# A change to a kernel

A Trainium2 kernel in raw Bass. Each change is traced through the code before it is run; then its result is given, and at the end why.

## The inputs

From the reference program:

~~~python
D_MODEL = 1024
BATCH = 1
SEQ = 1024
DEPTH = 1
GRID_W = 64
CTX_LEN = 256
N_MIXERS = 4
D_MIX = D_MODEL
D_GROUP = D_MIX // N_MIXERS
CHUNK = 64
SHORT_CONV = 3
N_DIR = 2
EPS = 1e-6
N_MOD = 6
GLA_HEADS = 4
GLA_DK = D_GROUP // (2 * GLA_HEADS)
GLA_DV = D_GROUP // GLA_HEADS
GLA_RANK = 16
GLA_TAU = 16.0
HY_ORDER = 2
HY_EMB = 33
HY_BANDS = (HY_EMB - 1) // 2
HY_FILTER_HIDDEN = 64
HY_DECAY_TARGET = 1e-2
HY_FAST_DECAY = 0.3
HY_SLOW_DECAY = 1.5
MB_HEADS = 4
MB_HEADDIM = D_GROUP // MB_HEADS
MB_STATE = 128
MB_GROUPS = 2
MB_CONV_CH = D_GROUP + 2 * MB_GROUPS * MB_STATE
DN_HEADS = 4
DN_DK = D_GROUP // DN_HEADS
DN_DV = D_GROUP // DN_HEADS
N_EXPERTS = 16
EC_CAPACITY = 2
D_EXPERT = 1024
GLA_COLS = 2 * GLA_HEADS * GLA_DK + 2 * D_GROUP + N_DIR * GLA_RANK
HY_COLS = (HY_ORDER + 1) * D_GROUP
MB_COLS = D_GROUP + MB_CONV_CH + N_DIR * MB_HEADS
DN_COLS = 4 * D_GROUP + 2 * N_DIR * DN_HEADS
D_IN_PROJ = GLA_COLS + HY_COLS + MB_COLS + DN_COLS
F32 = jnp.float32
~~~

The reference program's inputs, by name, type and shape:

~~~text
x: float32 [1, 1024, 1024]
c: float32 [1, 1024]
ctx: float32 [1, 256, 1024]
c_ctx: float32 [1024]
w_mod: float32 [1, 1024, 6144]
b_mod: float32 [1, 6144]
norm_g: float32 [1, 4, 1024]
w_in: float32 [1, 1024, 3640]
w_out: float32 [1, 1024, 1024]
gla_w2: float32 [1, 2, 16, 128]
gla_b: float32 [1, 2, 128]
gla_norm: float32 [1, 256]
hy_conv_w: float32 [1, 3, 768]
hy_conv_b: float32 [1, 768]
hy_w1: float32 [1, 33, 64]
hy_b1: float32 [1, 64]
hy_w2: float32 [1, 64, 64]
hy_b2: float32 [1, 64]
hy_w3: float32 [1, 64, 64]
hy_b3: float32 [1, 64]
hy_w4: float32 [1, 64, 1024]
hy_freq: float32 [1, 3, 64]
hy_d: float32 [1, 2, 256]
mb_conv_w: float32 [1, 3, 768]
mb_conv_b: float32 [1, 768]
mb_a_log: float32 [1, 2, 4]
mb_dt_bias: float32 [1, 2, 4]
mb_d: float32 [1, 4]
mb_norm: float32 [1, 256]
dn_conv_w: float32 [1, 3, 768]
dn_a_log: float32 [1, 2, 4]
dn_dt_bias: float32 [1, 2, 4]
dn_norm: float32 [1, 256]
moe_router: float32 [1, 1024, 16]
moe_w_gate: float32 [1, 16, 1024, 1024]
moe_w_up: float32 [1, 16, 1024, 1024]
moe_w_down: float32 [1, 16, 1024, 1024]
~~~

## The kernel

This version passes the check below. Parts that the changes do not touch are left out, as marked.

~~~python
import math
from collections import namedtuple
from contextlib import contextmanager
import numpy as np
import concourse.bass as bass
from concourse import mybir
F32 = mybir.dt.float32
F32R = mybir.dt.float32r
U32 = mybir.dt.uint32
ACT = mybir.ActivationFunctionType
ALU = mybir.AluOpType
AX = mybir.AxisListType
P = 128
D = 1024
KD = D // P
SEQ, CTX = 1024, 256
TOK = SEQ + CTX
CT, LT = CTX // P, SEQ // P
# ... lines 19 to 32 left out
NE = 16
# ... lines 34 to 36 left out
BANK = 512
# ... lines 38 to 45 left out
    low = (j <= c).astype(f)
# ... lines 47 to 64 left out
        offs, at = {}, 0
# ... lines 66 to 71 left out
BASE = SEQ // CLASSES
BT = BASE // P
def class_tokens(t):
    return CLASSES * P * (t % BT) + t // BT
BY_CLASS = np.concatenate([np.arange(r, SEQ, CLASSES) for r in range(CLASSES)])
# ... lines 77 to 79 left out
    half = np.stack([np.cos(th * (n + 0.5)), np.sin(th * (n + 0.5))]).astype(np.float32)[:, BY_CLASS]
    m = 4 * np.arange(BASE, dtype=np.float64)[:, None]
    taps = np.stack([np.stack([f(th * (m + at)) for at in (0, 2)]) for f in (np.cos, np.sin)]).astype(np.float32)
    turn = np.stack([np.cos(th[0]), np.sin(th[0]), -np.sin(th[0])]).astype(np.float32).reshape(3, BT, P)
# ... lines 84 to 95 left out
    (tab, _), (gla_tab, _) = tables()
    half, half_t, taps, turn = dft_tables()
# ... lines 98 to 100 left out
    def __init__(self, nc, at, end=SBUF_END):
        self.nc, self.at, self.end = nc, at, end
    def take(self, name, shape, dtype=F32):
        n = int(np.prod(shape[1:])) * 4
        t = self.nc.alloc_sbuf_tensor_at(name, list(shape), dtype, offset=self.at)
        self.at += (n + 31) // 32 * 32
        assert self.at <= self.end, (name, self.at, self.end)
        return t
# ... lines 109 to 137 left out
STAGES = []
@contextmanager
def Stage(nc, name, sems):
# ... lines 141 to 144 left out
    if not STAGES:
        STAGES.append(nc.alloc_semaphore("stage_ended"))
# ... lines 147 to 149 left out
        n, _, ring = n.partition("*")
# ... lines 151 to 153 left out
    block = Programs(nc, STAGES[0], 5 * (len(STAGES) - 1))
# ... lines 155 to 158 left out
def keep_busy(nc, S, bank, count):
    for _ in range(count):
        nc.tensor.matmul(S.ps[:, bank, 0:256], S.t("ident"), S.tab[:, 0:256], start=True, stop=True)
XB, PIECE_K = 10, 2
# ... lines 163 to 169 left out
        xt = [(plan if b >= 6 else over).take(f"x_tile{b}", [P, D]) for b in range(XB)]
        low = Plan(nc, S.yT_at, S.hT_at)
# ... lines 172 to 174 left out
        ss = low.take("x_sum", [P, T, 3])
# ... lines 176 to 320 left out
            def turn(t):
                pe.wait_ge(s.xs_done, t + 1)
                if t >= 2:
                    pe.wait_ge(s.evac_a, t - 1)
                    pe.wait_ge(s.evac_v, t - 1)
                for k in range(KD):
                    last = nc.tensor.transpose(S.ps[:, 6 * (t % 2) + k // 4, (k % 4) * P:(k % 4 + 1) * P],
                                               xn[t % 2][:, k::KD], S.t("ident"))
                last.then_inc(s.tr, 1)
# ... lines 330 to 352 left out
                    nc.tensor.transpose(S.ps[:, 7, 0:72], prow[:, :], S.t("ident")[0:72, 0:72]).then_inc(s.pcols_t, 1)
# ... lines 354 to 393 left out
def project_conv(nc, S, A, name, blocks, plan, norm, side, ctx=True, weights=None, later=False, part=None, ring=None, w=None, w_low=None,
                 act_at=None):
# ... lines 396 to 411 left out
        turned = {i: sum(len(groups[j]) for j in toks if j < i) + sum(n for j, n in side.extra.items() if j <= i)
                  for i in toks}
        side.first = {j: turned[j - 1] + len(groups[j - 1]) for j in side.extra}
        side.base = base
        @s.block.sync
        def _(sp):
            side.load(s, sp)
# ... lines 419 to 421 left out
        def _(pool):
            for b in range(2):
                last = nc.gpsimd.memset(line[b][:, 0:1], 0.0)
                last = nc.gpsimd.memset(line[b][:, 257:259], 0.0)
                last = nc.gpsimd.memset(line[b][:, 1283:1284], 0.0)
            last.then_inc(s.zeroed, 1)
# ... lines 428 to 673 left out
    def __init__(self, nc, S, o, gate, weight, gate_first, out, sq, stat, colmajor, banks, extra=None,
                 ready=False):
        self.ready = ready
        self.nc, self.S, self.o, self.gate, self.gate_first, self.out = nc, S, o, gate, gate_first, out
        self.w = weight
        self.sq, self.st, self.colmajor, self.banks, self.extra = sq, stat, colmajor, banks, extra
        self.held = {bank: g + 1 for g, bank in enumerate(banks)}
    def act(self, s, act):
        nc, st = self.nc, self.st
# ... lines 683 to 687 left out
        S = self.S
# ... lines 689 to 700 left out
        nc, o, sq, st, gate = self.nc, self.o, self.sq, self.st, self.gate
# ... lines 702 to 724 left out
        S = self.S
# ... lines 726 to 757 left out
    high = lambda k, x: h_high[k].rearrange("p a b -> p (a b)")[:, x.start - CTX:x.stop - CTX]
# ... lines 759 to 768 left out
        low = Plan(nc, S.yT_at, S.hT_at)
# ... lines 770 to 809 left out
        def _(pool):
            nc.gpsimd.memset(lr[32:33, :], 1.0).then_inc(s.ones, 1)
            pool.wait_ge(s.ones, 1)
            nc.gpsimd.memset(w2[:, :, :], 0.0).then_inc(s.w2, 1)
            pool.wait_ge(s.w_hi, 1)
            nc.gpsimd.tensor_tensor(S.w_low[:, :, 0:P], S.w[:, :, 0:P], cm_hi[0][:, :, :].bitcast(F32), ALU.subtract
                                    ).then_inc(s.w_lo_p, 1)
            for k in range(4, KD):
                pool.wait_ge(s.full_v, KD + k + 1)
                low_half(nc.gpsimd, k, HALVES[1]).then_inc(s.lo_p, 1)
# ... lines 820 to 1057 left out
            ch(nc.vector.tensor_scalar(mrow[:, 0, :], mrow[:, 0, :], S.t("ident")[0:4, 1:2], None, ALU.add))
            nc.vector.tensor_tensor(mrow[:, 0, :], mrow[:, 0, :], mrow[:, 1, :], ALU.mult).then_inc(s.rows_done, 1)
    plan.at = mark
    with Stage(nc, "gla_s", "cum exps prep_v prep_p attn masked o kv s_use s_ch o_out cleared split moved chain") as s:
        ex = [plan.take(f"gla_exp{b}", [P, 258]) for b in range(3)]
# ... lines 1063 to 1071 left out
        low = Plan(nc, S.yT_at, S.yT_at + 2 * SEQ * 4)
# ... lines 1073 to 1077 left out
        def _(sp):
            for k in range(1, 5):
                sp.dma_start(S.mb_high[k].bitcast(F32), h_high[k].bitcast(F32)).then_inc(s.moved, 16)
            load_weights(sp, S, A, MB0, MB_COLS - 8)
            sp.wait_ge(s.moved, 16 * 4)
# ... lines 1083 to 1202 left out
            def take(m):
                _, st, d, t = U[m]
                dve.wait_ge(s.o, m + 1 - NX)
                add_output(nc, dve, s, S.ps[:, 4 + m % 2, 0:DG], o, st, d, t, s.o_out)
# ... lines 1207 to 1218 left out
    first = st < T - st + 1
# ... lines 1220 to 1236 left out
        self.nc, self.S, self.dt, self.ga, self.cu, self.eu = nc, S, dt, ga, cu, eu
# ... lines 1238 to 1262 left out
        nc, ab = self.nc, self.abs
# ... lines 1264 to 1296 left out
    xt = plan.take("mb_x", [P, T, DG])
# ... lines 1298 to 1313 left out
    blocks = []
# ... lines 1315 to 1317 left out
        blocks.append(dict(col=256 + b * P, tap=24 + b, step=6, bias=42 + b, silu=True, colmajor=True, cm=cm, tok=tok,
                           latents=b >= 4))
    for b in range(2):
        blocks.append(dict(col=b * P, plain=True, colmajor=True, cm=None, tok=z[:, :, b * P:(b + 1) * P], latents=True))
    project_conv(nc, S, A, "mb_c", blocks, Plan(nc, small, small + 4 * 5152), norm, gates, part=S.mb_high, ring=ring,
                 w=S.w, w_low=S.w_low, act_at=S.stage_at + 3 * T * DG * 4)
    plan.at = mark
# ... lines 1325 to 1479 left out
    S.mb_y = nc.alloc_sbuf_tensor_at("mb_y", [P, 2, SEQ], F32, offset=S.stage_at + T * DG * 4)
# ... lines 1481 to 1488 left out
def deltanet(nc, S, A, norm):
# ... lines 1490 to 1506 left out
    blocks = []
    for b in range(6):
        tok = (qt, kt, vt)[b // 2][:, :, (b % 2) * P:(b % 2 + 1) * P]
        blocks.append(dict(col=b * P, tap=48 + b, step=6, bias=None, silu=True, colmajor=False, cm=None, tok=tok,
                           latents=b < 2))
# ... lines 1512 to 1515 left out
    low = Plan(nc, S.w_at, S.stage_at)
# ... lines 1517 to 1539 left out
        _, st, d, _ = U[n]
# ... lines 1541 to 1550 left out
        _, st, d, _ = U[n]
        at = st // 4 * P * 1024 + blocks_at(st, d) * 1024
# ... lines 1553 to 1564 left out
        at = st // 4 * P * 1024 + blocks_at(st, d) * 1024
# ... lines 1566 to 1583 left out
    def substitute(ops, ch, first=0, end=DB - 1):
# ... lines 1585 to 1605 left out
            def store(n):
                b = n % DN_RING
                sp.wait_ge(s.mt, n + 1)
                if n < NX:
                    sp.dma_start(A["dn_ma"][n, :, 0:512], MA[b][:, 0, :, :].rearrange("p h c -> p (h c)")
                                 ).then_inc(ma_st[b], 16)
                    return
                sp.wait_ge(s.at, lat(n))
                sp.dma_start(A["dn_ma"][n], MA[b][:, :, :, :].rearrange("p a h c -> p (a h c)")).then_inc(ma_st[b], 16)
            def blocks(n):
                sp.wait_ge(s.mt, n + 1)
                store_blocks(sp, n, MA[n % DN_RING], ma_st[n % DN_RING])
# ... lines 1618 to 1657 left out
                    last = nc.tensor.transpose(S.ps[:, 6, p * P:(p + 1) * P], Kb[n % 2][:, p * P:(p + 1) * P], S.t("ident"))
# ... lines 1659 to 1757 left out
            def turned(n):
                dve.wait_ge(s.kbt, n + 1)
                nc.vector.tensor_copy(KbT[n % 2][:, :, :].rearrange("p a c -> p (a c)"), S.ps[:, 6, 0:DG]).then_inc(s.kbc, 1)
# ... lines 1761 to 1802 left out
    with Stage(nc, "dn_s", "p5 p_sb pd tb dt rhs y yc z zc dz x tr wt ws vn qo ke kv s_new av o_out zero taken sub d_st chain "
# ... lines 1804 to 1852 left out
        def _(pool):
            pc = Chain(pool, s.pchain)
            for g in (1, 2):
                if g > 1:
                    pool.wait_ge(s.d_st, 16 * (g - 1))
                pc(clear(nc.gpsimd, pc))
                pool.wait_ge(g_in, gathered(g))
                take_blocks(nc.gpsimd).then_inc(s.taken, 1)
                pool.wait_ge(s.taken, g)
                substitute(nc.gpsimd, pc).then_inc(s.sub, 1)
        @s.block.tensor
        def _(pe):
            def p5(st, d):
# ... lines 1866 to 1873 left out
                D = (B1, B2)[d][i]
# ... lines 1875 to 1878 left out
            def pd(st, d):
# ... lines 1880 to 1884 left out
                D = (B2, B1)[d][i]
# ... lines 1886 to 2047 left out
        def _(dve):
# ... lines 2049 to 2053 left out
            def turned(st, d):
                n, t, b, i = unit(st, d)
                dve.wait_ge(bd_in[i], 64 * (st // 2 + 1))
                nc.vector.transpose(flat(B2[i]), flat(B1[i])).then_inc(s.tb, 1)
# ... lines 2058 to 2134 left out
    S.norm_end, S.hy_w = og_end, hy_w
# ... lines 2136 to 2138 left out
def gate_product(nc, S, out, t):
    c0, half = (CT + t) * P, slice(t % 2 * P, t % 2 * P + P)
    for k in range(KD):
        high, low = S.dn_high[k][:, t // 2, half], S.h_low[:, k, c0:c0 + P]
        nc.tensor.matmul(out, high, S.dn_wg_high[:, k, :], start=(k == 0), stop=False)
        nc.tensor.matmul(out, low, S.dn_wg_high[:, k, :], start=False, stop=False)
        last = nc.tensor.matmul(out, high, S.dn_wg_low[:, k, :], start=False, stop=(k == KD - 1))
    return last
class DeltaGates(Side):
# ... lines 2148 to 2150 left out
        self.nc, self.S, self.A, self.qt, self.kt, self.qT, self.kT = nc, S, A, qt, kt, qT, kT
# ... lines 2152 to 2155 left out
        self.ss = small.take("dn_norms", [P, 3, T + LT, HEADS])
# ... lines 2157 to 2170 left out
    def start_act(self, s, act):
        nc, ab = self.nc, self.abs
# ... lines 2173 to 2191 left out
    def unit_rows(self, ch, x, at, n, done):
        nc, ss = self.nc, self.ss
# ... lines 2194 to 2197 left out
    def k_squares(self, s, dve, ch, b):
        nc, half = self.nc, self.kt[:, :, b * P:(b + 1) * P]
# ... lines 2200 to 2202 left out
    def dve(self, s, dve, ch, i):
        nc, eu, be, ss = self.nc, self.eu, self.be, self.ss
# ... lines 2205 to 2232 left out
    def act(self, s, act, i):
        nc, ss = self.nc, self.ss
# ... lines 2235 to 2246 left out
    def pe(self, s, pe, i):
        nc, S, ident = self.nc, self.S, self.S.t("ident")
# ... lines 2249 to 2300 left out
class FilterLayers(Side):
# ... lines 2302 to 2305 left out
        self.nc, self.A, self.at = nc, A, plan.at
# ... lines 2307 to 2316 left out
        self.end = plan.at
# ... lines 2318 to 2344 left out
    def taps(self, n):
        bank = 6 - 2 * (n % 2)
        for q in range(2):
            r, lt = self.rows(q), self.order[n]
# ... lines 2349 to 2385 left out
def hyena(nc, S, A, norm):
    plan = Plan(nc, S.stage_at)
    v = plan.take("hy_v", [P, LT, DG])
    x1 = plan.take("hy_x1", [P, LT, DG])
    mark = plan.at
    blocks = []
# ... lines 2392 to 2394 left out
        blocks.append(dict(col=b * P, tap=b, step=6, bias=18 + b, silu=False, colmajor=False, cm=cm, tok=tok,
                           by_class=True))
    side = FilterLayers(nc, A, Plan(nc, S.norm_end))
    side.ps = S.ps
# ... lines 2399 to 2402 left out
    side.order = ORDER_T
# ... lines 2404 to 2407 left out
    low = Plan(nc, S.hT_at, S.stage_at)
    taps = low.take("hy_taps", [P, LT, 2, 2, DG])
    fwd = low.take("hy_fwd", [P, 2, LT, BASE])
# ... lines 2411 to 2414 left out
    high = plan.at
# ... lines 2416 to 2425 left out
    fwd_in, y_back = nc.alloc_semaphore("hy_fwd_in"), nc.alloc_semaphore("hy_y_back")
    w_out_in = nc.alloc_semaphore("out_w_in")
    S.w_out = Plan(nc, S.hT_at + KD * D * 4, S.stage_at).take("w_out", [P, KD, D])
# ... lines 2429 to 2431 left out
    with Stage(nc, "hy_f", "tables turn_in d_in centre conv_1 conv_2 x2 taps tapped first skipped mixed even odd copied turned added_even "
# ... lines 2433 to 2441 left out
        turn = plan.take("hy_turn", [P, 3, BT])
# ... lines 2443 to 2457 left out
        def _(pe):
# ... lines 2459 to 2465 left out
            def even(b):
# ... lines 2467 to 2558 left out
        def _(act):
            last = blocks[-1]
            at = last["tap"] + last["step"]
            nc.scalar.activation(conv[:, LAT_AT:1283], line[:, LAT_AT:1283], ACT.Identity,
                                 bias=S.pcols[:, last["bias"]:last["bias"] + 1], scale=S.pcols[:, at:at + 1]).then_inc(s.centre, 1)
# ... lines 2564 to 2566 left out
            for b in range(BT):
# ... lines 2568 to 2576 left out
                for j, w in enumerate((2, 2, 1, 1)):
                    last = nc.scalar.activation(tu[:, j, :], S.ps[:, 4 + j, :], ACT.Copy, scale=turn[:, w, b:b + 1])
                last.then_inc(s.turned, 1)
# ... lines 2580 to 2596 stand in the diff
        p2 = plan.take("hy_p2", [P, CLASSES, 2, P])
        ab = plan.take("hy_ab", [P, 2, 2, P])
        cd = plan.take("hy_cd", [P, 2, 2, P])
        ev = plan.take("hy_odd", [P, 2, 2, P])
# ... lines 2601 to 2607 stand in the diff
                sp.dma_start(inv[:, q, :, :], A["dft_inv"][q].rearrange("(t p) k -> p t k", p=P)).then_inc(s.tab, 16)
            sp.wait_ge(s.fwd, 4 * BT - 2)
            load_out(sp, 0)
            sp.wait_ge(w_out_in, 32)
            sp.wait_ge(y_back, 16 * len(KEPT))
        @s.block.tensor
        def _(pe):
# ... lines 2615 to 2623 left out
            def inverse(u):
# ... lines 2625 to 2632 left out
                for r in range(CLASSES):
                    bank, at = 4 + r // 2, (r % 2) * 256
                    first, end = b == 0 and r % 2 == 0, b == BT - 1 and r % 2 == 1
                    if o == 0:
                        for h in range(2):
                            nt = BT * r + h
                            for q in range(2):
                                last = nc.tensor.matmul(S.ps[:, bank, at + h * P:at + h * P + P],
                                                        inv[:, q, b, nt * P:(nt + 1) * P], W[:, g, b, r, q, :],
                                                        start=first and h == q == 0, stop=end and h == q == 1)
                    else:
                        for q in range(2):
                            last = nc.tensor.matmul(S.ps[:, bank, at:at + BASE], W[:, g, b, r, q, :],
                                                    inv[:, q, b, r * BASE:(r + 1) * BASE],
# ... lines 2647 to 2683 stand in the diff
            def put(j):
                act.wait_ge(s.part, j + 1)
                nc.scalar.activation(S.part[j][:, :], S.ps[:, 6:8, :].rearrange("p a b -> p (a b)"), ACT.Copy).then_inc(s.put, 1)
            for u, o, g, b in UNITS:
                if u >= 2:
                    act.wait_ge(s.odd_half, u - 1)
                if u:
# ... lines 2691 to 2716 stand in the diff
                u, o, g, b = UNITS[u]
                dve.wait_ge(s.even, u + 1)
                if u >= 2:
                    dve.wait_ge(s.fwd, u - 1)
# ... lines 2721 to 2774 left out
    SPENT.extend([fwd_in, win_in, y_back, w_out_in] + S.hy_w)
HALF_AT = 32
KEPT = (0, 1, 4, 5)
PART = (1, 3, 5, 7)
def project_out(nc, S, A):
# ... lines 2780 to 2804 stand in the diff
        def tile_cols(x, t):
            return x[:, :, t * P:(t + 1) * P]
        @s.block.sync
        def _(sp):
            sp.dma_start(rt[:, :, :], A["moe_router"][0].rearrange("(k p) n -> p k n", p=P)).then_inc(s.r_in, 16)
            for j in range(2):
                sp.dma_start(rr[KD * j:KD * j + KD, :], A["rows"][1 + j, :].rearrange("(k p) -> k p", p=P)).then_inc(s.rr_in, 16)
# ... lines 2812 to 2816 left out
            for t in range(LT + 1):
# ... lines 2818 to 2821 left out
                if t >= 1:
# ... lines 2823 to 2825 left out
                    if u < ADDED:
                        sp.wait_ge(s.x1d, u + 1)
                        sp.dma_start(A["out"][0, u * P:(u + 1) * P, :], x1[:, u, :]).then_inc(S.x_out, 16)
            for b in range(2):
                sp.wait_ge(s.h2s[b], 16 * LT // 2)
# ... lines 2831 to 2851 stand in the diff
                pe.wait_ge(s.ht_v, t)
            for k in range(KD):
                if k == 0 and t == LT - 1:
                    pe.wait_ge(s.x1h, 1)
                elif k == 0 or k == KD // 2 and t == LT - 1:
                    pe.wait_ge(s.x1d, t + 1)
                last = nc.tensor.transpose(S.ps[:, 4 + k // 4, (k % 4) * P:(k % 4 + 1) * P],
                                           x1[:, t, k * P:(k + 1) * P], S.t("ident"))
                if k % 4 == 3:
                    last.then_inc(s.tr, 1)
        def router(pe, t):
            if t >= 1:
                pe.wait_ge(s.lgd, t)
            else:
                pe.wait_ge(s.shifted, 1)
            for k in range(KD):
                if k % 4 == 0:
                    pe.wait_ge((s.ht_a, s.ht_v)[k // 4], t + 1)
                last = nc.tensor.matmul(S.ps[:, 6, 0:NE], hT[:, k, :], rs[:, 0, k, :], start=(k == 0), stop=(k == KD - 1))
            last.then_inc(s.lg, 1)
        def turned(pe, t):
            pe.wait_ge(s.af, t + 1)
# ... lines 2874 to 2927 stand in the diff
            nc.scalar.activation(st[:, t, 1:2], st[:, t, 0:1], ACT.Sqrt, bias=S.eps[:, 0:1], scale=1.0 / D
                                 ).then_inc(s.rt, 1)
        def square_x(act, t):
            act.wait_ge(s.x1d, t + 1)
            nc.scalar.activation(S.junk[:, :], x1[:, t, :], ACT.Square, accum_out=st[:, t, 3:4]).then_inc(s.ss2, 1)
            act.wait_ge(s.ss2, t + 1)
            nc.scalar.activation(st[:, t, 4:5], st[:, t, 3:4], ACT.Sqrt, bias=S.eps[:, 0:1], scale=1.0 / D
                                 ).then_inc(s.rt2, 1)
# ... lines 2936 to 2969 stand in the diff
            for x in sm:
                ch(nc.vector.memset(x[:, NE:HALF_AT], 0.0))
# ... lines 2972 to 2980 stand in the diff
            dve.wait_ge(s.r_in, 16)
            for j in range(2):
                nc.vector.tensor_tensor(rs[:, j, :, :], rt[:, :, :], rc[:, j, :].unsqueeze(2).to_broadcast([P, KD, NE]), ALU.mult
                                        ).then_inc(s.rs, 1)
            dve.wait_ge(s.rows_in, 48)
            def logits(u):
                dve.wait_ge(s.lg, u + 1)
                nc.vector.scalar_tensor_tensor(lt[u % 2][:, :], S.ps[:, 6, 0:NE], st[:, u, 2:3], cb[:, :], ALU.mult, ALU.add
                                               ).then_inc(s.lgd, 1)
                dve.wait_ge(s.lgd, u + 1)
                nc.vector.tensor_reduce(st[:, u, 6:7], lt[u % 2][:, :], AX.X, ALU.max, negate=True).then_inc(s.mx, 1)
# ... lines 2992 to 2998 stand in the diff
                nc.vector.tensor_copy(hT[:, 4:8, :], S.ps[:, 5, :].rearrange("p (k c) -> p k c", c=P)
                                      ).then_inc(s.ht_v, 1)
            def store(u):
                dve.wait_ge(s.at, u + 1)
                h, c = HALF_AT * (u // 4), u % 4 * P
                nc.vector.tensor_copy(affT[h:h + HALF_AT, c:c + P], S.ps[h:h + HALF_AT, 7, 0:P]).then_inc(s.at_o, 1)
            def normed(t):
                dve.wait_ge(s.rt2, t + 1)
                ch(nc.vector.reciprocal(st[:, t, 2:3], st[:, t, 4:5]))
                if t >= 2:
                    dve.wait_ge(s.h2s[t % 2], 16 * (t // 2))
# ... lines 3010 to 3038 stand in the diff
                    c = slice(h * 512, h * 512 + 512)
                    nc.vector.scalar_tensor_tensor(tm[t % 2][:, c], S.ps[:, 2 * (t % 2) + h, :], st[:, t, 2:3], rows[:, 0, c],
                                                   ALU.mult, ALU.mult).then_inc(s.y_sc, 1)
# ... lines 3042 to 3059 stand in the diff
def piece_at(q):
    if q < 8:
# ... lines 3062 to 3071 left out
def experts(nc, S, A):
    N = NE * PIECES
    plan = Plan(nc, S.moe_at, S.raw_at)
    wh = [plan.take(f"w_hi{i}", [P, 2048], F32R) for i in range(RING)]
    wl = [plan.take(f"w_lo{i}", [P, 2048], F32R) for i in range(RING)]
# ... lines 3077 to 3085 left out
    high = Plan(nc, S.raw_at + EARLY * 8192, S.x1_at)
# ... lines 3087 to 3094 left out
    cut = early.take("top_join", [P, 4, NE])
    last = Plan(nc, S.moe_at)
    S.m = [last.take(f"moe_rows{t}", [P, D]) for t in range(LT)]
    S.g = last.take("gate_row", [P, D])
    S.m_in = [nc.alloc_semaphore(f"fin_m_in{t}") for t in range(LT)]
    S.g_in = nc.alloc_semaphore("fin_g_in")
    S.fin_at = last.at
    flat = lambda x: x[:, :, :].rearrange("p k c -> p (k c)")
    two = lambda b: S.ps[:, b:b + 2, :].rearrange("p a b -> p (a b)")
    with Stage(nc, "moe", "chain picked turned cols hi lo used xtr xh_done xl_done sg hid atr ah al y half") as s:
        @s.block.sync
        def _(sp):
            for q in range(N):
                if q >= RAW:
                    sp.wait_ge(s.lo, q - RAW + 1)
                load_piece(sp, S, A, q)
            sp.wait_ge(S.y_added, NE * 16 + 16)
            for t in range(LT):
                sp.dma_start(S.m[t][:, :], A["moe_sum"][t * P:(t + 1) * P, :]).then_inc(S.m_in[t], 16)
                if t == 0:
                    sp.dma_start(S.g[:, :], A["rows"][3, :].partition_broadcast(P)).then_inc(S.g_in, 16)
# ... lines 3116 to 3143 left out
                last = nc.tensor.transpose(S.ps[:, k // 4, (k % 4) * P:(k % 4 + 1) * P], xs[:, k::KD], S.t("ident"))
# ... lines 3145 to 3149 left out
                last = nc.tensor.transpose(S.ps[:, k // 4, (k % 4) * P:(k % 4 + 1) * P], a[:, k::KD], S.t("ident"))
            last.then_inc(s.atr, 1)
        def product(pe, q, h, l, bank, halves=(0, 1), done=s.used):
# ... lines 3153 to 3162 left out
        def _(pe):
            pe.wait_ge(s.picked, 1)
            first = slice(0, NE)
            for b, (x, half) in enumerate(((val, first), (back, second), (idf, first), (idf, second))):
                last = nc.tensor.transpose(S.ps[:, b, 0:NE], x[half, :], S.t("ident")[half, half])
# ... lines 3168 to 3324 left out
    st = plan.take("moe_stats", [P, LT, 3])
    with Stage(nc, "fin", "ss rt chain sc out st st_sum") as s:
        @s.block.sync
        def _(sp):
            for t in range(ADDED, LT - 1):
                sp.wait_ge(s.out, t + 1 - ADDED)
                sp.dma_start(A["out"][0, t * P:(t + 1) * P, :], m[t][:, :]).then_inc(s.st, 16)
            for h in range(2):
                sp.wait_ge(s.out, LT - ADDED + h)
                c = slice(h * 512, h * 512 + 512)
                sp.dma_start(A["out"][0, (LT - 1) * P:, c], m[LT - 1][:, c]).then_inc(s.st, 16)
            sp.wait_ge(s.st, 16 * (LT - ADDED) + 16)
        @s.block.gpsimd
        def _(pool):
            pool.wait_ge(S.x_out, 16 * ADDED)
            for t in range(ADDED):
                pool.wait_ge(s.sc, t + 1)
                pool.dma_start(A["out"][0, t * P:(t + 1) * P, :], m[t][:, :], accum_op=ALU.add).then_inc(s.st_sum, 16)
            pool.wait_ge(s.st_sum, 16 * ADDED)
        @s.block.scalar
        def _(act):
            for t in range(LT):
                act.wait_ge(S.m_in[t], 16)
                if t:
                    act.wait_ge(s.ss, t)
                nc.scalar.activation(sq[:, :], m[t][:, :], ACT.Square, accum_out=st[:, t, 0:1]).then_inc(s.ss, 1)
                act.wait_ge(s.ss, t + 1)
                nc.scalar.activation(st[:, t, 1:2], st[:, t, 0:1], ACT.Sqrt, bias=S.eps[:, 0:1], scale=1.0 / D
                                     ).then_inc(s.rt, 1)
# ... lines 3354 to 3375 left out
def program(nc, A):
    S = Store()
    SPENT.clear()
    STAGES.clear()
    (tab, S.off), (gla_tab, S.goff) = tables()
    S.gn = gla_tab.shape[1]
    plan = Plan(nc, SBUF0)
    S.tab = plan.take("tables", [P, tab.shape[1]])
    S.spare_at = plan.at
    plan.at += 8192
    S.pcols = plan.take("param_cols", [P, 69])
    S.norm_cols = plan.take("norm_cols", [P, 3, 2])
# ... lines 3388 to 3436 left out
    def t(name):
        o, n = S.off[name]
        return S.tab[:, o:o + n]
    S.t = t
    with nc.psum_tensor("ps", [P, 8, BANK], F32) as ps, nc.semaphore("w_ready") as w_ready, nc.semaphore("w_first") as w_first, \
            nc.semaphore("xs_in") as xs_in, nc.semaphore("y_added") as y_added, nc.semaphore("x_out") as x_out, \
            nc.semaphore("raw_in0") as raw_in0, nc.semaphore("raw_in1") as raw_in1, \
            nc.semaphore("raw_in2") as raw_in2, nc.semaphore("raw_in3") as raw_in3, \
            nc.semaphore("raw_in4") as raw_in4, nc.semaphore("raw_in5") as raw_in5:
# ... lines 3446 to 3450 left out
            def _(dve):
                nc.vector.memset(S.eps[:, :], EPS)
                nc.vector.memset(S.eps64[:, :], EPS * HV)
                nc.vector.memset(S.one[:, :], 1.0)
                nc.vector.memset(S.zero[:, :], 0.0)
                nc.vector.memset(S.ones[:, :], 1.0)
# ... lines 3457 to 3466 left out
            def _(sp):
                sp.wait_ge(S.w_ready, S.w_count)
# ... lines 3469 to 3476 left out
def declare(nc, arrays):
    A = {n: nc.dram_tensor("in_" + n, a.shape, F32, kind="ExternalInput").ap() for n, a in arrays.items()}
    A["rows"] = nc.dram_tensor("rows", (4, D), F32, kind="Internal").ap()
# ... lines 3480 to 3496 left out
~~~

## The check

Each version is built for the chip and then run in the instruction-level simulator with its race detector on. The run must end, and the outputs must be finite and agree with the reference within bounds. A version can fail by a data race, a semaphore race, a deadlock, NaN or inf, wrong values, a read of memory that it has not written, or a refusal by the build. The simulator fills memory that was never written with NaN and refuses most reads of bytes that still belong to an earlier tile.

## Change 1, to the kernel above

~~~diff
--- before.py
+++ after.py
@@ -2580,17 +2580,10 @@
     low = Plan(nc, S.hT_at, S.stage_at)
     inv = low.take("hy_inv", [P, 2, BT, SEQ])
     assert low.at <= S.hT_at + KD * D * 4
-    S.w_out_low = nc.alloc_sbuf_tensor_at("w_out_lo", [P, KD, D], F32R, offset=S.hT_at + KD * D * 4)
-    S.y_low = nc.alloc_sbuf_tensor_at("yT_lo", [P, KD, SEQ], F32R, offset=S.yT_at)
-    S.w_out_rest = nc.alloc_sbuf_tensor_at("w_out_hi_rest", [P, 4, D], F32R, offset=low.at)
-    assert low.at + 4 * D * 4 == S.hT_at + KD * D * 4
-    wo, wl, wh, yl = S.w_out, S.w_out_low, S.w_out_rest, S.y_low
-    yh = [nc.alloc_sbuf_tensor_at(f"yT_hi_part{j}", [P, 4, P], F32R, offset=S.stage_at - (4 - j) * 2048)
-          for j in range(len(PART))]
     S.part = [nc.alloc_sbuf_tensor_at(f"y_part{j}", [P, D], F32, offset=at)
               for j, at in enumerate((SBUF_END - 8288, SBUF_END - 4192, S.spare_at, S.spare_at + 4096))]
     plan = Plan(nc, high)
-    with Stage(nc, "hy_d", "tab fwd even odd_half ab x p yc pq w inv z fin w_hi w_lo y_hi y_lo part put") as s:
+    with Stage(nc, "hy_d", "tab fwd even odd_half ab x p yc pq w inv z fin part put") as s:
         W = plan.take("hy_w", [P, 2, BT, CLASSES, 2, P])
         X = plan.take("hy_x", [P, CLASSES, 2, P])
         p1 = plan.take("hy_p1", [P, CLASSES, 2, P])
@@ -2601,7 +2594,6 @@
         X8 = X[:, :, :, :].rearrange("p s q c -> p (s q) c")
         assert plan.at <= SBUF_END - 8288
         UNITS = [(u, u // (2 * BT), u // BT % 2, u % BT) for u in range(4 * BT)]
-        tile_of = lambda x, t: x[:, 4:8, t * P:(t + 1) * P]
         @s.block.sync
         def _(sp):
             for q in range(2):
@@ -2647,37 +2639,38 @@
                                                     start=first and q == 0, stop=end and q == 1)
                     if end:
                         last.then_inc(s.inv, 1)
-            def part(j):
-                pe.wait_ge(s.w_lo, 4)
-                pe.wait_ge(s.y_lo, j + 1)
-                if j:
+            def part(j, first, end):
+                if j and first == 4:
                     pe.wait_ge(s.put, j)
-                y_low = tile_of(yl, PART[j])
-                for k in range(4):
+                for k in range(first, end):
                     for h in range(2):
-                        out, c = S.ps[:, 6 + h, :], slice(h * 512, h * 512 + 512)
-                        nc.tensor.matmul(out, yh[j][:, k, :], wh[:, k, c], start=(k == 0), stop=False)
-                        nc.tensor.matmul(out, yh[j][:, k, :], wl[:, 4 + k, c], start=False, stop=False)
-                        last = nc.tensor.matmul(out, y_low[:, k, :], wh[:, k, c], start=False, stop=(k == 3))
-                last.then_inc(s.part, 1)
+                        last = nc.tensor.matmul(S.ps[:, 6 + h, :], S.yT[:, k, PART[j] * P:PART[j] * P + P],
+                                                S.w_out[:, k, h * 512:h * 512 + 512], start=(k == 4), stop=(k == 7))
+                if end == 8:
+                    last.then_inc(s.part, 1)
+            pe.wait_ge(w_out_in, 16)
+            pe.wait_ge(y_back, 16 * len(KEPT))
+            part(0, 4, 5)
             spectrum(2)
+            part(0, 5, 8)
             spectrum(3)
             pe.wait_ge(s.tab, 32)
             inverse(0)
+            part(1, 4, 5)
             inverse(1)
-            part(0)
+            part(1, 5, 8)
             inverse(2)
             spectrum(4)
             spectrum(5)
             inverse(3)
-            part(1)
+            part(2, 4, 8)
             inverse(4)
             spectrum(6)
             spectrum(7)
             inverse(5)
-            part(2)
+            part(3, 4, 6)
             inverse(6)
-            part(3)
+            part(3, 6, 8)
             inverse(7)
         @s.block.scalar
         def _(act):
@@ -2691,26 +2684,13 @@
                     act.wait_ge(s.ab, u)
                 nc.scalar.activation(ev[:, :, :, :].rearrange("p r q c -> p (r q c)"), S.ps[:, 2 * (u % 2) + 1, :], ACT.Copy
                                      ).then_inc(s.even, 1)
-                if u == 0:
-                    act.wait_ge(w_out_in, 16)
-                    for k in range(4):
-                        nc.scalar.activation(wh[:, k, :], wo[:, 4 + k, :], ACT.Copy).then_inc(s.w_hi, 1)
-                if u == 1:
-                    act.wait_ge(y_back, 16 * len(KEPT))
-                    for j, t in enumerate(PART):
-                        nc.scalar.activation(yh[j][:, :, :], tile_of(S.yT, t), ACT.Copy).then_inc(s.y_hi, 1)
-                if u in (3, 5):
-                    put(u // 2 - 1)
-            put(2)
+                if u == 2:
+                    put(0)
+                if u == 3:
+                    put(1)
+                if u == 5:
+                    put(2)
             put(3)
-        @s.block.gpsimd
-        def _(pool):
-            for k in range(4):
-                pool.wait_ge(s.w_hi, k + 1)
-                nc.gpsimd.tensor_tensor(wl[:, 4 + k, :], wo[:, 4 + k, :], wh[:, k, :], ALU.subtract).then_inc(s.w_lo, 1)
-            for j, t in enumerate(PART):
-                pool.wait_ge(s.y_hi, j + 1)
-                nc.gpsimd.tensor_tensor(tile_of(yl, t), tile_of(S.yT, t), yh[j][:, :, :], ALU.subtract).then_inc(s.y_lo, 1)
         @s.block.vector
         def _(dve):
             def unit(u):
@@ -2780,25 +2760,29 @@
     wo = S.w_out
     low = Plan(nc, S.hT_at, S.hT_at + KD * D * 4)
     rows = low.take("row_broadcasts", [P, 3, D])
-    yh = [low.take("yT_hi0", [P, KD, P], F32R)]
-    yl, wl = S.y_low, S.w_out_low
+    xt = [low.take(f"res_x{b}", [P, D]) for b in range(2)]
+    tm = [low.take(f"res_tmp{b}", [P, D]) for b in range(2)]
+    y_high = [low.take("yT_hi0", [P, KD, P], F32R)]
+    yl = nc.alloc_sbuf_tensor_at("yT_lo", [P, KD, SEQ], F32R, offset=S.yT_at)
+    wl = nc.alloc_sbuf_tensor_at("w_out_lo", [P, KD, D], F32R, offset=S.hT_at + KD * D * 4)
     low = Plan(nc, S.hT_at + 2 * KD * D * 4)
     h2 = [low.take(f"h2_{b}", [P, D]) for b in range(2)]
     hT = low.take("h2T", [P, KD, P])
     st = low.take("out_stats", [P, LT, 8])
-    w_first = low.take("w_out_hi_first", [P, 4, D], F32R)
-    wh = [w_first[:, k, :] for k in range(4)] + [S.w_out_rest[:, k, :] for k in range(4)]
-    xt = [low.take(f"res_x{b}", [P, D]) for b in range(2)]
-    tm = [low.take(f"res_tmp{b}", [P, D]) for b in range(2)]
-    yh.append(low.take("yT_hi1", [P, KD, P], F32R))
+    wh = low.take("w_out_hi", [P, KD, D], F32R)
+    y_high.append(low.take("yT_hi1", [P, KD, P], F32R))
     rt = low.take("router", [P, KD, NE])
-    sm = [low.take(f"aff{b}", [P, HALF_AT]) for b in range(2)]
+    sm = [low.take(f"aff{b}", [P, HALF_AT]) for b in range(4)]
     rr = low.take("row_blocks", [2 * KD, P])
     rc = low.take("row_cols", [P, 2, KD])
     rs = low.take("router_scaled", [P, 2, KD, NE])
     cb = low.take("router_shift", [P, NE])
     lt = [low.take(f"logits{b}", [P, NE]) for b in range(2)]
     x1, affT = S.x1, S.affT
+    half = [nc.alloc_sbuf_tensor_at(f"yT_hi_half{j}", [P, 4, P], F32R, offset=at)
+            for j, at in enumerate((S.x1_at + 6 * D * 4, S.x1_at + 6 * D * 4 + 2048, low.at))]
+    assert low.at + 2048 <= S.x1_at - 8192
+    yh = [half[(0, 1, 0, 2)[PART.index(t)]] if t in PART else y_high[t // 2 % 2] for t in range(LT)]
     with Stage(nc, "out", "rows_in r_in x_in*2 y ss rt y_sc x1d ss2 rt2 h2m h2d h2s*2 tr ht_a ht_v lg mx ex af at at_o "
                           "chain zero zst yh yl wh wl rr_in rr_t rc rs shift shifted x1h lgd h2l joined") as s:
         cut = lambda t: slice(0, 4 if t in PART else KD)
@@ -2831,21 +2815,26 @@
             sp.wait_ge(s.zst, 16 * LT)
         @s.block.gpsimd
         def _(pool):
-            for t in range(LT):
-                if t + 1 < LT:
-                    pool.wait_ge(s.yl, t + 1)
-                    pool.wait_ge(s.yh, t + 2)
-                    k = cut(t + 1)
-                    nc.gpsimd.tensor_tensor(tile_cols(yl, t + 1)[:, k, :], tile_cols(S.yT, t + 1)[:, k, :],
-                                            yh[(t + 1) % 2][:, k, :], ALU.subtract).then_inc(s.yl, 1)
-                if t == LT - 1:
-                    break
-                pool.wait_ge(s.y_sc, t + 1)
-                pool.wait_ge(s.x_in[t % 2], 16 * (t // 2 + 1))
-                nc.gpsimd.tensor_tensor(x1[:, t, :], tm[t % 2][:, :], xt[t % 2][:, :], ALU.add).then_inc(s.x1d, 1)
+            def lower(t):
+                pool.wait_ge(s.yl, t)
+                pool.wait_ge(s.yh, t + 1)
+                k = cut(t)
+                nc.gpsimd.tensor_tensor(tile_cols(yl, t)[:, k, :], tile_cols(S.yT, t)[:, k, :], yh[t][:, k, :],
+                                        ALU.subtract).then_inc(s.yl, 1)
+            def shifted(t):
                 pool.wait_ge(s.rows_in, 48)
                 pool.wait_ge(s.h2m, t + 1)
                 nc.gpsimd.tensor_tensor(h2[t % 2][:, :], h2[t % 2][:, :], rows[:, 2, :], ALU.add).then_inc(s.h2d, 1)
+            lower(1)
+            for t in range(LT):
+                if t + 2 < LT:
+                    lower(t + 2)
+                if t < LT - 1:
+                    pool.wait_ge(s.y_sc, t + 1)
+                    pool.wait_ge(s.x_in[t % 2], 16 * (t // 2 + 1))
+                    nc.gpsimd.tensor_tensor(x1[:, t, :], tm[t % 2][:, :], xt[t % 2][:, :], ALU.add).then_inc(s.x1d, 1)
+                if t >= 1:
+                    shifted(t - 1)
         def turn_rows(pe, t):
             if t >= 1:
                 pe.wait_ge(s.ht_a, t)
@@ -2874,54 +2863,59 @@
             if t >= 1:
                 pe.wait_ge(s.at_o, t)
             h = HALF_AT * (t // 4)
-            nc.tensor.matmul(S.ps[h:h + HALF_AT, 7, 0:P], sm[t % 2][:, :], S.t("ident"), start=True, stop=True).then_inc(s.at, 1)
-        def order(t):
-            return (0, 1, 2, 3) if t in PART else (4, 5, 6, 7, 0, 1, 2, 3)
+            nc.tensor.matmul(S.ps[h:h + HALF_AT, 7, 0:P], sm[t % 4][:, :], S.t("ident"), start=True, stop=True).then_inc(s.at, 1)
+        def blocks(t):
+            return range(4 if t in PART else KD)
         def product(t, h, k):
             out, c = S.ps[:, 2 * (t % 2) + h, :], slice(h * 512, (h + 1) * 512)
-            nc.tensor.matmul(out, yh[t % 2][:, k, :], wh[k][:, c], start=(k == order(t)[0]), stop=False)
-            nc.tensor.matmul(out, yh[t % 2][:, k, :], wl[:, k, c], start=False, stop=False)
-            return nc.tensor.matmul(out, yl[:, k, t * P:(t + 1) * P], wh[k][:, c], start=False, stop=(k == order(t)[-1]))
+            nc.tensor.matmul(out, yh[t][:, k, :], wh[:, k, c], start=(k == 0), stop=False)
+            nc.tensor.matmul(out, yh[t][:, k, :], wl[:, k, c], start=False, stop=False)
+            return nc.tensor.matmul(out, yl[:, k, t * P:(t + 1) * P], wh[:, k, c], start=False, stop=(k == blocks(t)[-1]))
         @s.block.tensor
         def _(pe):
-            pe.wait_ge(s.rr_in, 32)
-            nc.tensor.transpose(S.ps[:, 7, 0:2 * KD], rr[:, :], S.t("ident")[0:2 * KD, 0:2 * KD]).then_inc(s.rr_t, 1)
-            keep_busy(nc, S, 6, 4)
+            keep_busy(nc, S, 6, 6)
             pe.wait_ge(s.yl, 1)
-            for k in order(0):
-                if k < 4:
-                    pe.wait_ge(s.wl, k + 1)
+            for k in range(KD):
+                pe.wait_ge(s.wl, k + 1)
                 for h in range(2):
                     last = product(0, h, k)
             last.then_inc(s.y, 1)
-            pe.wait_ge(s.rs, 2)
-            for k in range(KD):
-                last = nc.tensor.matmul(S.ps[:, 6, 0:NE], S.ones[:, :], rs[:, 1, k, :], start=(k == 0), stop=(k == KD - 1))
-            last.then_inc(s.shift, 1)
-            for t in range(1, LT + 3):
-                if t < LT:
-                    pe.wait_ge(s.yl, t + 1)
-                    if t >= 2:
-                        pe.wait_ge(s.y_sc, t - 1)
-                for h in range(2):
-                    if h == 1 and 2 <= t <= LT + 1:
-                        router(pe, t - 2)
-                    if t < LT:
-                        for k in order(t):
-                            last = product(t, h, k)
-                if t < LT:
-                    last.then_inc(s.y, 1)
-                if 1 <= t <= LT:
-                    turn_rows(pe, t - 1)
+            pe.wait_ge(s.rr_in, 32)
+            nc.tensor.transpose(S.ps[:, 7, 0:2 * KD], rr[:, :], S.t("ident")[0:2 * KD, 0:2 * KD]).then_inc(s.rr_t, 1)
+            for t in range(1, LT):
+                pe.wait_ge(s.yl, t + 1)
+                if t >= 2:
+                    pe.wait_ge(s.y_sc, t - 1)
+                for k in blocks(t):
+                    product(t, 0, k)
+                if t >= 2:
+                    turn_rows(pe, t - 2)
+                else:
+                    pe.wait_ge(s.rs, 2)
+                    for k in range(KD):
+                        last = nc.tensor.matmul(S.ps[:, 6, 0:NE], S.ones[:, :], rs[:, 1, k, :], start=(k == 0), stop=(k == KD - 1))
+                    last.then_inc(s.shift, 1)
+                for k in blocks(t):
+                    last = product(t, 1, k)
+                last.then_inc(s.y, 1)
+                if t >= 2:
+                    router(pe, t - 2)
                 if t >= 3:
                     turned(pe, t - 3)
+            for t in (LT - 2, LT - 1):
+                turn_rows(pe, t)
+                router(pe, t)
+            for t in (LT - 3, LT - 2, LT - 1):
+                turned(pe, t)
         def square_y(act, t):
             if t in PART:
                 act.wait_ge(s.joined, PART.index(t) + 1)
             else:
                 act.wait_ge(s.y, t + 1)
+            if t >= 2:
+                act.wait_ge(s.ss2, t - 1)
             if t >= 1:
-                act.wait_ge(s.ss2, t)
+                act.wait_ge(s.ss, t)
             y = S.ps[:, 2 * (t % 2):2 * (t % 2) + 2, :].rearrange("p a b -> p (a b)")
             nc.scalar.activation(S.junk[:, :], y, ACT.Square, accum_out=st[:, t, 0:1]).then_inc(s.ss, 1)
             act.wait_ge(s.ss, t + 1)
@@ -2936,34 +2930,39 @@
         @s.block.scalar
         def _(act):
             nc.scalar.activation(yh[0][:, :, :], tile_cols(S.yT, 0), ACT.Copy).then_inc(s.yh, 1)
-            for k in range(4):
-                nc.scalar.activation(wh[k], wo[:, k, :], ACT.Copy).then_inc(s.wh, 1)
-            for t in range(LT + 2):
-                if t + 1 < LT:
-                    if t >= 1:
-                        act.wait_ge(s.y, t)
-                    k = cut(t + 1)
-                    nc.scalar.activation(yh[(t + 1) % 2][:, k, :], tile_cols(S.yT, t + 1)[:, k, :], ACT.Copy).then_inc(s.yh, 1)
-                if t == LT:
-                    square_x(act, LT - 1)
-                    act.wait_ge(s.tr, 2 * t - 1)
-                    nc.scalar.activation(hT[:, 0:4, :], S.ps[:, 4, :].rearrange("p (k c) -> p k c", c=P), ACT.Copy
-                                         ).then_inc(s.ht_a, 1)
+            for k in range(KD):
+                nc.scalar.activation(wh[:, k, :], wo[:, k, :], ACT.Copy).then_inc(s.wh, 1)
+            def high(t):
+                k = cut(t)
+                if t >= 4:
+                    act.wait_ge(s.y, t - 3)
+                nc.scalar.activation(yh[t][:, k, :], tile_cols(S.yT, t)[:, k, :], ACT.Copy).then_inc(s.yh, 1)
+            def exponential(u):
+                act.wait_ge(s.mx, u + 1)
+                nc.scalar.activation(sm[u % 4][:, 0:NE], lt[u % 2][:, :], ACT.Exp, bias=st[:, u, 6:7],
+                                     accum_out=st[:, u, 7:8]).then_inc(s.ex, 1)
+            def turn_left(u):
+                act.wait_ge(s.tr, 2 * u + 1)
+                nc.scalar.activation(hT[:, 0:4, :], S.ps[:, 4, :].rearrange("p (k c) -> p k c", c=P), ACT.Copy
+                                     ).then_inc(s.ht_a, 1)
+            high(1)
+            for t in range(LT):
+                if t + 2 < LT:
+                    high(t + 2)
+                if t >= 3:
+                    exponential(t - 3)
                 if t >= 2:
-                    u = t - 2
-                    act.wait_ge(s.mx, u + 1)
-                    nc.scalar.activation(sm[u % 2][:, 0:NE], lt[u % 2][:, :], ACT.Exp, bias=st[:, u, 6:7],
-                                         accum_out=st[:, u, 7:8]).then_inc(s.ex, 1)
+                    turn_left(t - 2)
+                if t >= 1:
+                    square_x(act, t - 1)
                 if t == LT - 1:
                     nc.scalar.activation(st[:, t, 7:8], S.eps[:, 0:1], ACT.Sqrt)
-                    square_y(act, t)
-                if 1 <= t < LT:
-                    act.wait_ge(s.tr, 2 * t - 1)
-                    nc.scalar.activation(hT[:, 0:4, :], S.ps[:, 4, :].rearrange("p (k c) -> p k c", c=P), ACT.Copy
-                                         ).then_inc(s.ht_a, 1)
-                if t < LT - 1:
-                    square_y(act, t)
-                    square_x(act, t)
+                square_y(act, t)
+            turn_left(LT - 2)
+            square_x(act, LT - 1)
+            turn_left(LT - 1)
+            for u in (LT - 3, LT - 2, LT - 1):
+                exponential(u)
         @s.block.vector
         def _(dve):
             ch = Chain(dve, s.chain)
@@ -2972,9 +2971,9 @@
             nc.vector.memset(S.zrow[:, :], 0.0).then_inc(s.zero, 1)
             dve.wait_ge(s.yh, 1)
             nc.vector.tensor_tensor(tile_cols(yl, 0), tile_cols(S.yT, 0), yh[0][:, :, :], ALU.subtract).then_inc(s.yl, 1)
-            for k in range(4):
+            for k in range(KD):
                 dve.wait_ge(s.wh, k + 1)
-                nc.vector.tensor_tensor(wl[:, k, :], wo[:, k, :], wh[k], ALU.subtract).then_inc(s.wl, 1)
+                nc.vector.tensor_tensor(wl[:, k, :], wo[:, k, :], wh[:, k, :], ALU.subtract).then_inc(s.wl, 1)
             dve.wait_ge(s.rr_t, 1)
             nc.vector.tensor_copy(rc[:, :, :].rearrange("p j k -> p (j k)"), S.ps[:, 7, 0:2 * KD]).then_inc(s.rc, 1)
             dve.wait_ge(s.rc, 1)
@@ -2992,7 +2991,7 @@
             def affinity(u):
                 dve.wait_ge(s.ex, u + 1)
                 ch(nc.vector.reciprocal(st[:, u, 5:6], st[:, u, 7:8]))
-                nc.vector.tensor_scalar(sm[u % 2][:, 0:NE], sm[u % 2][:, 0:NE], st[:, u, 5:6], None, ALU.mult
+                nc.vector.tensor_scalar(sm[u % 4][:, 0:NE], sm[u % 4][:, 0:NE], st[:, u, 5:6], None, ALU.mult
                                         ).then_inc(s.af, 1)
             def turn(u):
                 dve.wait_ge(s.tr, 2 * u + 2)
@@ -3010,29 +3009,30 @@
                 nc.vector.scalar_tensor_tensor(h2[t % 2][:, :], x1[:, t, :], st[:, t, 2:3], rows[:, 1, :],
                                                ALU.mult, ALU.mult).then_inc(s.h2m, 1)
             for t in range(LT):
+                y = S.ps[:, 2 * (t % 2):2 * (t % 2) + 2, :].rearrange("p a b -> p (a b)")
+                if t >= 3:
+                    logits(t - 3)
+                if t >= 4:
+                    store(t - 4)
+                if t >= 3:
+                    affinity(t - 3)
                 if t >= 2:
-                    logits(t - 2)
-                    affinity(t - 2)
+                    turn(t - 2)
                 if t in PART:
                     dve.wait_ge(s.y, t + 1)
-                    y = S.ps[:, 2 * (t % 2):2 * (t % 2) + 2, :].rearrange("p a b -> p (a b)")
                     nc.vector.tensor_tensor(y, y, S.part[PART.index(t)][:, :], ALU.add).then_inc(s.joined, 1)
                 if t >= 1:
-                    turn(t - 1)
+                    normed(t - 1)
                 dve.wait_ge(s.rt, t + 1)
                 ch(nc.vector.reciprocal(st[:, t, 2:3], st[:, t, 1:2]))
                 if t >= 2:
                     dve.wait_ge(s.x1d, t - 1)
-                y = S.ps[:, 2 * (t % 2):2 * (t % 2) + 2, :].rearrange("p a b -> p (a b)")
                 if t < LT - 1:
                     nc.vector.scalar_tensor_tensor(tm[t % 2][:, :], y, st[:, t, 2:3], rows[:, 0, :], ALU.mult, ALU.mult
                                                    ).then_inc(s.y_sc, 1)
                     if t == 0:
                         dve.wait_ge(s.shift, 1)
                         nc.vector.tensor_copy(cb[:, :], S.ps[:, 6, 0:NE]).then_inc(s.shifted, 1)
-                    normed(t)
-                    if t >= 3:
-                        store(t - 3)
                     continue
                 dve.wait_ge(s.x_in[t % 2], 16 * (t // 2 + 1))
                 for h in range(2):
@@ -3042,18 +3042,21 @@
                     dve.wait_ge(s.y_sc, LT + h)
                     nc.vector.tensor_tensor(x1[:, t, c], tm[t % 2][:, c], xt[t % 2][:, c], ALU.add
                                             ).then_inc((s.x1h, s.x1d)[h], 1)
-            store(LT - 4)
+            turn(LT - 2)
+            logits(LT - 3)
             logits(LT - 2)
             turn(LT - 1)
             dve.wait_ge(s.x1h, 1)
             dve.wait_ge(s.x1d, LT)
             normed(LT - 1)
-            store(LT - 3)
+            affinity(LT - 3)
+            logits(LT - 1)
             affinity(LT - 2)
+            affinity(LT - 1)
+            store(LT - 4)
             dve.wait_ge(s.h2m, LT)
             nc.vector.tensor_tensor(h2[(LT - 1) % 2][:, :], h2[(LT - 1) % 2][:, :], rows[:, 2, :], ALU.add).then_inc(s.h2l, 1)
-            logits(LT - 1)
-            affinity(LT - 1)
+            store(LT - 3)
             store(LT - 2)
             store(LT - 1)
 PIECES, RAW, RING, EARLY = 12, 6, 4, 4
~~~

### Trace

**Step 1. The hunks, in order.**
- `hyena`: drops `S.w_out_low`, `S.y_low`, `S.w_out_rest`, `yh` and the semaphores `w_hi w_lo y_hi y_lo`.
- hy_d PE: `part(j, first, end)` multiplies fp32 `S.yT` by fp32 `S.w_out` into banks 6 and 7, in pieces.
- hy_d ACT: the copies go and the `put` calls move. The gpsimd block goes.
- `project_out` layout: `xt`, `tm` move down, `wh` becomes one 32 KiB tile, `sm` has four slots, and three `half` tiles appear, two of them inside x1's tile 6.
- Pool: `lower` runs two tiles ahead, `shifted` one behind.
- PE: `turn_rows` and `router` lag by two, `turned` by three. ACT and DVE are reordered to match, with new tails.

**Step 2. Operands and accumulation in `part`.** Each k runs `start=(k == 4), stop=(k == 7)` per bank. Part 0 is cut into k=4, then `spectrum(2)`, then k=5..7. Does the interleaving clear bits in banks 6 and 7? The ACT copy reads spectra from `2 * (u % 2) + 1`, so that line shows banks 1 and 3. `inverse` uses `4 + r // 2`, banks 4 and 5. The Trainium skill's PSUM page says a starting matmul clears only its own bank, so the partial sum survives. Both operands are fp32, [128,128] against [128,512], one bank each.

**Step 3. Data for `part`.** PE waits `w_out_in` 16 and `y_back` 64. The old ACT code took the same two values before reading `wo[:, 4:8]` and the same yT tiles. The second weight half is issued only after `s.fwd` 6, so 16 can only mean the first load. The y_back issue is in left-out lines.

**Step 4. Does the part/put order lock?**
- `put(0)` follows even(2) on ACT, and part 0 ends before spectrum(3).
- `part(1,4,5)` waits put 1. `put(1)` follows even(3), and PE has issued spectrum(3) by then.
- ACT stalls in put(1) until inverse(1) and `part(1,5,8)`; those need units 0 and 1, whose even copies are past.
- `part(2,4,8)` waits put 2. `put(2)` follows even(5), with spectrum(5) ahead of inverse(3).
- `part(3,4,6)` waits put 3, given at u=5; put(3) is last.

`part(3,6,8)` needs no wait, since banks 6 and 7 were already handed over. There is no cycle in the printed lines.

**Step 5. Space.** The lower area holds rows 12288 + xt 8192 + tm 8192 + y_high0 4096 = 32768, exactly its end, and `<=` admits it. Above: 8192+4096+256+32768+4096+512+512+512+64+1024+64+128 = 52224, against 51968 before. With half[2] it is 54272. The new assert against `S.x1_at - 8192` has its constants in left-out lines.

**Step 6. yh slots.** Tiles 0,2,4,6 use y_high 0,1,0,1; tiles 1,3,5,7 use half 0,1,0,2. `high(t)` waits `s.y` t-3 from t=4.
- high(4) waits 1: product(0) is over.
- high(5) waits 2: product(1) is over, and it waited yl 2, so Pool's read of half0 is over too.
- high(6) waits 3: product(2) is over.

Each [P,4,P] half tile is indexed only with k below 4, through `cut` and `blocks`.

**Step 7. half0 and half1 inside `x1[:, 6, :]`.** Pool writes x1 tile 6 after `y_sc` 7, which follows rt 7, which follows y 7; products 3 and 5 are over. Pool's own lower(5) finished, because lower(6) waited yl 6. What occupied these bytes when the stage starts? `S.part[0]` at `SBUF_END - 8288` must live until DVE joins tile 1. The position of x1 relative to SBUF_END is in left-out lines, so overlap is neither shown nor excluded.

**Step 8. First trips of `out`.** PE product(0) needs yl 1 and wl 1..8; DVE makes all eight before waiting `rr_t`, which PE gives just after product(0). At PE t=1, product h=0, then rs 2, then shift. DVE t=0 waits shift before `shifted`; shift depends on rs, which DVE made earlier. Pool: lower(1), lower(2), x1d 1. ACT t=1: square_x(0), then square_y(1) after joined 1. DVE t=1: joined, then normed(0) on rt2 1. These close.

**Step 9. A middle trip, t=4.** PE waits yl 5 and y_sc 3, then product, turn_rows(2), product, y 5, router(2), turned(1). router(2) needs lgd 2, from DVE logits(1) on lg 2, given by PE at t=3. DVE store(0) waits at 1, also PE t=3. affinity(1) waits ex 2, and ACT runs exponential(1) first. turn_left(2) and turn(2) follow tr 5 and 6. normed(3) waits rt2 4: Pool's x1d 4 needs y_sc 4 from DVE t=3. No value waits on a later instruction of its own queue.

**Step 10. Rings.** hT is rewritten after tr of tile u, and PE issued router(u-1) before turn_rows(u); matmuls complete in order by the TensorE page. `sm[u % 4]`: exponential(4) waits mx 5, DVE had passed store(0) on at 1, so turned(0) is done. `lt`: logits(7) follows affinity(5), which waited ex 6. st column 2: the y scale at t, normed(t) at t+1, logits at t+3. tm: x1d t-1 precedes each reuse.

**Step 11. x1d has two incrementers.** Pool gives 1..7, DVE the eighth. Could DVE's come early? DVE t=7 runs normed(6), which waits rt2 7, which ACT gives after x1d 7. The order is closed.

**Step 12. Tail.** PE: turn_rows(6), router(6), turn_rows(7), router(7), turned 5,6,7. DVE: turn(6), logits(5), logits(6), turn(7), normed(7), affinity(5), logits(7), affinity(6), affinity(7), store(4). ACT: turn_left(6), square_x(7), turn_left(7), then exponentials 5..7. router(7) needs lgd 7 and both copies of tile 7, all ahead. turned(5) waits at_o 5, given by store(4), whose at 5 came at PE t=7. Each later store meets its matmul. normed(7) waits h2s[1] 48, for tiles 1, 3 and 5; Pool did shifted(5) at t=6. The sync queue's loads and stores are partly left out; a load of t before a store of t-1 fits Pool's order.

**Step 13. PSUM reuse.** product(t) waits y_sc t-1, so banks of t-2 were scaled, after ACT's square via rt. For PART tiles ACT waits `joined`. Banks 4 to 7 are guarded by ht_a/ht_v, lgd and at_o.

**Step 14. Weighing.** No printed line gives a fault. The riskiest new access is ACT's early write of half0 in x1 tile 6; its later overwrite is closed by `pool.wait_ge(s.y_sc, t + 1)`, while its freedom at stage start rests on an unseen address. Clobbering part 0 would rank next, then the new space assert. The forecast is a pass.

Verdict before the run: it passes the check (chance of passing: 68 in 100).

### Result

The version passed the check. It also gave the right result on a Trainium2 chip.

## Why change 1 passed

A near version deadlocked:

~~~text
DeadlockException: Deadlock detected!
simulate(): machine quiescent with 28 timeline(s) still parked — deadlock:
  core 0 I-10428: parked on SemWait { wait: SyncWait { sync_type: semaphore, id: 180, ant_name: Some("out_at_o0"), wait_mode: sem_ge_imm, wait_value: Some(4), wait_reg: None }, receive_overhead_ns: 29 }
  core 0 I-10600: parked on SemWait { wait: SyncWait { sync_type: semaphore, id: 172, ant_name: Some("out_tr0"), wait_mode: sem_ge_imm, wait_value: Some(13), wait_reg: None }, receive_overhead_ns: 8 }
[cut]
~~~

From that version to this one (the hunks that bear on the fault; 9 others are left out):

~~~diff
--- before.py
+++ after.py
@@ -3010,8 +3011,9 @@
             for t in range(LT):
                 y = S.ps[:, 2 * (t % 2):2 * (t % 2) + 2, :].rearrange("p a b -> p (a b)")
-                if t >= 1:
-                    normed(t - 1)
                 if t >= 3:
                     logits(t - 3)
+                if t >= 4:
+                    store(t - 4)
+                if t >= 3:
                     affinity(t - 3)
                 if t >= 2:
@@ -3030,6 +3034,4 @@
                         dve.wait_ge(s.shift, 1)
                         nc.vector.tensor_copy(cb[:, :], S.ps[:, 6, 0:NE]).then_inc(s.shifted, 1)
-                    if t >= 4:
-                        store(t - 4)
                     continue
                 dve.wait_ge(s.x_in[t % 2], 16 * (t // 2 + 1))
@@ -3042,5 +3044,4 @@
                                             ).then_inc((s.x1h, s.x1d)[h], 1)
             turn(LT - 2)
-            store(LT - 5)
             logits(LT - 3)
             logits(LT - 2)
~~~

The easiest break is the bank-7 handshake at the last trip, t = 7. PE there runs `turned(pe, t - 3)`, that is turned(4), which waits `pe.wait_ge(s.at_o, t)` for 4. Only DVE's store(3) brings at_o to 4. PE issues turn_rows(6), which gives tr 13 and 14, after turned(4).

This version puts `if t >= 4: store(t - 4)` near the top of each DVE trip. Store(3) therefore runs at t = 7, needing at 4, which turned(3) gave in PE's trip 6. It stands ahead of `turn(LT - 2)`, which waits tr 14.

In the near version store(t - 4) stood inside the `if t < LT - 1` branch, so the loop ended at store(2). `store(LT - 5)`, also store(3), came after `turn(LT - 2)`. The message shows I-10428 waiting for at_o 4, which matches PE's turned(4). It also shows I-10600 waiting for tr 13, which matches ACT's turn_left(6). DVE is likely parked in turn(6) on tr 14; its line is not shown. The cycle is turned(4), store(3), turn(6), turn_rows(6), turned(4).

The deciding rule comes from the code: each queue runs in its written order, so an increment must not stand behind a wait that depends on it.

The trace in hindsight. The forecast was right. Step 12 decided it, with step 9. Step 9 traced store(0) and turned(1) at t = 4. Step 12 says store(4)'s "at 5 came at PE t=7", which assumes turned(4) has passed at_o 4. The trace never names store(3) at DVE's t = 7, the pair that the near version broke, so the main risk was closed only by implication. Steps 2, 3, 5, 7 and 12 leaned partly on left-out lines: spectrum's banks, the loads, the addresses of x1 and `S.part`, and the sync queue. The pass settles step 5's assert, since the build accepted it, and for the simulator step 7's doubt about half0 over `S.part[0]`. On the chip, the right result is one run's evidence.

To carry over. When a change shifts pipelined stages across engine queues, trace the last loop trip and the hand-off to the tail: an increment guarded by an `if` inside the loop must not slip behind a tail wait that depends on it.
